# A change to a kernel

A Trainium2 kernel in Tile. Each change is traced through the code before it is run; then its result is given, and at the end why.

## The inputs

From the reference program:

~~~python
D_MODEL = 2048
BATCH = 1
SEQ = 256
DEPTH = 1
MEM_TOKENS = 256
HEAD_DIM = 64
N_Q_HEADS = 16
N_KV_HEADS = 4
Q_PER_KV = N_Q_HEADS // N_KV_HEADS
ATTN_WIDTH = N_Q_HEADS * HEAD_DIM
KV_WIDTH = N_KV_HEADS * HEAD_DIM
WINDOW = 128
BLOCK = 128
ROPE_THETA = 10000.0
CONV_WIDTH = 1024
CONV_K = 3
X_HEADS = 4
X_HEAD_DIM = 128
X_WIDTH = X_HEADS * X_HEAD_DIM
FFN_HIDDEN = -(-(8 * D_MODEL) // (3 * 256)) * 256
EPS = 1e-6
IN_SIZES = (ATTN_WIDTH, KV_WIDTH, KV_WIDTH, CONV_WIDTH, CONV_WIDTH, CONV_WIDTH, D_MODEL, D_MODEL)
IN_WIDTH = ATTN_WIDTH + 2 * KV_WIDTH + 3 * CONV_WIDTH + 2 * D_MODEL
kernel_name = "hybrid_gated_swa_shortconv_xattn_block"
_drawn_inputs = setup_inputs
def setup_inputs(seed: int = 0) -> dict:
    key = jax.random.key(seed)
    ks = jax.random.split(key, 20)
    f32 = jnp.float32
    def w(k, shape, fan_in):
        return jax.random.normal(k, shape, f32) * (fan_in ** -0.5)
    def gain(k, shape):
        return 1.0 + 0.01 * jax.random.normal(k, shape, f32)
    return {
        "x": jax.random.normal(ks[0], (BATCH, SEQ, D_MODEL), f32),
        "mem": jax.random.normal(ks[1], (BATCH, MEM_TOKENS, D_MODEL), f32),
        "g_mix": gain(ks[2], (DEPTH, D_MODEL)),
        "w_in": w(ks[3], (DEPTH, D_MODEL, IN_WIDTH), D_MODEL),
        "conv_w": w(ks[4], (DEPTH, CONV_K, CONV_WIDTH), CONV_K),
        "attn_sinks": 0.5 * jax.random.normal(ks[5], (DEPTH, N_Q_HEADS), f32),
        "w_attn_proj": w(ks[6], (DEPTH, ATTN_WIDTH, D_MODEL), ATTN_WIDTH),
        "w_conv_proj": w(ks[7], (DEPTH, CONV_WIDTH, D_MODEL), CONV_WIDTH),
        "w_mix_out": w(ks[8], (DEPTH, D_MODEL, D_MODEL), D_MODEL),
        "g_xattn": gain(ks[9], (DEPTH, D_MODEL)),
        "g_mem": gain(ks[10], (DEPTH, D_MODEL)),
        "w_xq": w(ks[11], (DEPTH, D_MODEL, X_WIDTH), D_MODEL),
        "w_xkv": w(ks[12], (DEPTH, D_MODEL, 2 * X_WIDTH), D_MODEL),
        "w_xo": w(ks[13], (DEPTH, X_WIDTH, D_MODEL), X_WIDTH),
        "g_ffn": gain(ks[14], (DEPTH, D_MODEL)),
        "w_ffn_in": w(ks[15], (DEPTH, D_MODEL, 2 * FFN_HIDDEN), D_MODEL),
        "w_ffn_out": w(ks[16], (DEPTH, FFN_HIDDEN, D_MODEL), FFN_HIDDEN),
        "g_final": gain(ks[17], (D_MODEL,)),
    }
def setup_inputs(seed=0):
    import zlib
    import numpy as np
    out = dict(_drawn_inputs(seed))
    spreads = {}
    factors = {'g_mix': 5.835,
     'attn_sinks': 200.0,
     'g_xattn': 64.0,
     'g_mem': 64.0,
     'g_ffn': 200.0,
     'g_final': 179.84}
    for name, (base, spread) in spreads.items():
        noise = np.random.default_rng([zlib.crc32(name.encode()), seed]).standard_normal(out[name].shape)
        drawn = base * np.exp(spread * noise) if base else spread * noise
        out[name] = __import__('jax').numpy.asarray(drawn.astype(out[name].dtype))
    for name, factor in factors.items():
        out[name] = (out[name] * factor).astype(out[name].dtype)
    return out
~~~

## The kernel

This version passes the check below.

~~~python
from contextlib import ExitStack, nullcontext
import numpy as np
import concourse.bass as bass
import concourse.tile as tile
from concourse import mybir
from concourse.masks import make_identity
from concourse._compat import with_exitstack
F32 = mybir.dt.float32
F32R = mybir.dt.float32r
AF = mybir.ActivationFunctionType
ALU = mybir.AluOpType
AX = mybir.AxisListType
PSUM = bass.MemoryType.PSUM
P = 128
D = 2048
T = 256
NT = T // P
KD = D // P
HD = 64
NH = 16
NKV = 4
AW = NH * HD
KVW = NKV * HD
CW = 1024
KC = CW // P
XH = 4
XHD = 128
XW = XH * XHD
FF = 5632
KF = FF // P
EPS = 1e-6
C = 512
NK = 2
NEG = -3.0e38
@with_exitstack
def hybrid_block(ctx, tc, a, out):
    nc = tc.nc
    const = ctx.enter_context(tc.tile_pool(name="const", bufs=1))
    xp = ctx.enter_context(tc.tile_pool(name="xp", bufs=1))
    wp = ctx.enter_context(tc.tile_pool(name="wp", bufs=2))
    sp = ctx.enter_context(tc.tile_pool(name="sp", bufs=3))
    tiny = ctx.enter_context(tc.tile_pool(name="tiny", bufs=4))
    acc = ctx.enter_context(tc.tile_pool(name="acc", bufs=5, space=PSUM))
    tps = ctx.enter_context(tc.tile_pool(name="tps", bufs=3, space=PSUM))
    def split(hi, lo, src):
        nc.scalar.copy(hi, src)
        nc.vector.tensor_tensor(out=lo, in0=src, in1=hi.bitcast(F32), op=ALU.subtract)
    def rows_kp(W):
        v = W.rearrange("(k p) n -> p k n", p=P)
        return lambda k0, n: v[:, k0:k0 + n, :]
    def rows_pk(W, m):
        v = W.rearrange("(c p k) n -> c p k n", p=P, k=m)
        return lambda k0, n: v[k0 // m][:, k0 % m:k0 % m + n, :]
    pending = []
    def weights(W, kt, c0, cols, hooks, lead=0):
        tiles = list(range(lead)) + list(range(lead, kt, NK))
        for i, k0 in enumerate(tiles):
            for f in (hooks or {}).get(k0, ()):
                f()
            if i:
                for _ in range(-(-len(pending) // min(len(tiles) - i, C // P))):
                    next(pending.pop(0), None)
            n = 1 if k0 < lead else min(NK, kt - k0)
            raw = wp.tile([P, NK, C], F32, tag="raw", name="raw", bufs=5)
            nc.sync.dma_start(raw[:, :n, :cols], W(k0, n)[:, :, c0:c0 + cols])
            hi = wp.tile([P, NK, C], F32R, tag="whi", name="whi", bufs=3)
            lo = wp.tile([P, NK, C], F32R, tag="wlo", name="wlo", bufs=3)
            split(hi[:, :n, :cols], lo[:, :n, :cols], raw[:, :n, :cols])
            yield k0, n, hi, lo
    def gemm_ft(W, kt, X, c0, evac, cols=C, hooks=None):
        nm = cols // P
        ps = [acc.tile([P, C], F32, tag="acc", name="acc") for _ in range(nm)]
        for k0, n, hi, lo in weights(W, kt, c0, cols, hooks):
            for m in range(nm):
                ms = slice(m * P, (m + 1) * P)
                for k in range(n):
                    kk = k0 + k
                    nc.tensor.matmul(
                        ps[m], lhsT=hi[:, k, ms], rhs=X[:, kk].rearrange("p s t -> p (s t)"),
                        start=(kk == 0), stop=False,
                    )
                    nc.tensor.matmul(
                        ps[m][:, :T], lhsT=lo[:, k, ms], rhs=X[:, kk, 0, :],
                        start=False, stop=(kk == kt - 1),
                    )
        steps = []
        for m in range(nm):
            t2 = sp.tile([P, T], F32, tag="half", name="half")
            nc.scalar.copy(t2, ps[m][:, T:])
            steps.append(evac(m, ps[m][:, :T], t2))
            next(steps[-1])
        pending.extend(steps)
    def gemm_tf(W, kt, X, c0, evac, cols=C, hooks=None, last=1, lead=0, head=1):
        ps = [acc.tile([P, C], F32, tag="acc", name="acc") for _ in range(NT)]
        def part(t, k0, n, hi, lo):
            tsl = slice(t * P, (t + 1) * P)
            o = ps[t][:, :cols]
            for k in range(n):
                kk = k0 + k
                xh, xl = X[:, kk, 0, tsl], X[:, kk, 1, tsl]
                nc.tensor.matmul(o, lhsT=xh, rhs=hi[:, k, :cols], start=(kk == 0), stop=False)
                nc.tensor.matmul(o, lhsT=xh, rhs=lo[:, k, :cols], start=False, stop=False)
                nc.tensor.matmul(o, lhsT=xl, rhs=hi[:, k, :cols], start=False, stop=(kk == kt - 1))
        held = []
        for i, wt in enumerate(weights(W, kt, c0, cols, hooks, lead)):
            held.append(wt)
            if i + 1 < head or kt - NK * last < wt[0] + wt[1] < kt:
                continue
            end = held[-1][0] + held[-1][1] == kt
            with tc.manual_schedule(engines={mybir.EngineType.PE}) if end and last > 1 else nullcontext():
                for t in range(NT):
                    for w in held:
                        part(t, *w)
                    if end:
                        evac(t, ps[t][:, :cols])
            held = []
    def add(out_, p0, p1):
        nc.vector.tensor_tensor(out=out_, in0=p0, in1=p1, op=ALU.add)
    ident = const.tile([P, P], F32, name="ident")
    make_identity(nc, ident)
    warm = const.tile([P, 1], F32, name="warm")
    nc.gpsimd.memset(warm, 0.0)
    nc.scalar.activation(warm, warm, AF.Square)
    mhalf = const.tile([P, NT], F32, name="mhalf")
    nc.gpsimd.memset(mhalf, -0.5)
    ones = const.tile([P, P], F32, name="ones")
    nc.gpsimd.memset(ones, 1.0)
    def gain(n, m):
        o = const.tile([P, KD], F32, name=n)
        if m == KD:
            nc.sync.dma_start(o, a[n][0].rearrange("(p k) -> p k", k=m))
        else:
            nc.sync.dma_start(o.rearrange("p (c k) -> p c k", k=m), a[n][0].rearrange("(c p k) -> p c k", p=P, k=m))
        return o
    g_mix = gain("g_mix", KD)
    heat = tps.tile([P, C], F32, tag="tp", name="heat")
    for i in range(32):
        nc.tensor.matmul(heat[:, :P], lhsT=ident, rhs=ident, start=True, stop=True)
    mask = const.tile([P, 2, P], F32, name="mask")
    nc.gpsimd.memset(mask, 0.0)
    nc.gpsimd.affine_select(
        out=mask[:, 1, :], in_=mask[:, 1, :], compare_op=ALU.is_ge, fill=NEG,
        base=0, pattern=[[-1, P]], channel_multiplier=1,
    )
    nc.gpsimd.affine_select(
        out=mask[:, 0, :], in_=mask[:, 0, :], compare_op=ALU.is_gt, fill=NEG,
        base=0, pattern=[[1, P]], channel_multiplier=-1,
    )
    def sumsq(src, ss):
        junk = sp.tile([P, C], F32, tag="junk", name="junk", bufs=1)
        nc.scalar.activation(junk, src, AF.Square, accum_out=ss)
    def rstd_sum(ss):
        s1 = tiny.tile([P, NT], F32, tag="s1sum", name="s1sum")
        nc.vector.tensor_reduce(s1, ss, axis=AX.X, op=ALU.add)
        return rstd_from(s1)
    def rstd_from(ss):
        n = ss.shape[1]
        ms = tiny.tile([P, n], F32, tag=f"ms{n}", name="ms")
        nc.vector.tensor_scalar(ms, ss, 1.0 / D, EPS, op0=ALU.mult, op1=ALU.add)
        r = tiny.tile([P, n], F32, tag=f"rstd{n}", name="rstd")
        nc.gpsimd.tensor_tensor(out=r, in0=ms, in1=mhalf[:, :n], op=ALU.pow)
        return r
    Q = 32
    NJ = T // Q
    sel = const.tile([P, Q], F32, name="sel")
    nc.gpsimd.tensor_tensor(out=sel, in0=ident[:, 0:Q], in1=ident[:, Q:2 * Q], op=ALU.add)
    for i in (2, 3):
        nc.gpsimd.tensor_tensor(out=sel, in0=sel, in1=ident[:, i * Q:(i + 1) * Q], op=ALU.add)
    def feat(stage, m, k0, n, kx, g, X, j0=0, nj=NJ):
        nt = nj * Q
        xt = sp.tile([P, n, nt], F32, tag="xt", name="xt", bufs=2)
        v = stage.rearrange("p j (a k) -> p k j a", k=m)
        for k in range(n):
            nc.vector.transpose(xt[:, k, :].rearrange("p (j b) -> p j b", b=Q), v[:, k0 + k, j0:j0 + nj, :])
        high_low([xt[:, k, :] for k in range(n)], kx, g, X, slice(j0 * Q, j0 * Q + nt))
    def high_low(srcs, kx, g, X, tsl=slice(0, T)):
        for k, src in enumerate(srcs):
            gk = g[:, kx + k:kx + k + 1]
            xh, xl = X[:, kx + k, 0, tsl], X[:, kx + k, 1, tsl]
            nc.scalar.activation(xh, src, AF.Copy, scale=gk)
            nc.vector.scalar_tensor_tensor(
                out=xl, in0=src, scalar=gk, in1=xh.bitcast(F32), op0=ALU.mult, op1=ALU.subtract)
    def stage_in(stage, src, i, j0=0, nj=NJ, eng=nc.sync):
        v = src.rearrange("(j b) (i f) -> i b j f", b=Q, i=P // Q)
        eng.dma_start(stage[Q * i:Q * (i + 1), j0:j0 + nj, :], v[i][:, j0:j0 + nj, :])
    def stage_rms(stage, name):
        ss = tiny.tile([P, NJ], F32, tag="ssj", name="ssj")
        for j in range(NJ):
            sumsq(stage[:, j, :], ss[:, j:j + 1])
        z = sp.tile([P, NJ, Q], F32, tag="rw", name="z", bufs=2)
        nc.vector.tensor_tensor(
            out=z, in0=ss.unsqueeze(2).broadcast_to([P, NJ, Q]), in1=sel.unsqueeze(1).broadcast_to([P, NJ, Q]),
            op=ALU.mult)
        ps = tps.tile([P, T], F32, tag="tp", name="ssp")
        nc.tensor.matmul(ps, lhsT=ones, rhs=z.rearrange("p j b -> p (j b)"), start=True, stop=True)
        w = sp.tile([P, NT, P], F32, tag="rw", name="w", bufs=2)
        nc.vector.tensor_tensor(
            out=w, in0=ps.rearrange("p (t n) -> p t n", n=P), in1=ident.unsqueeze(1).broadcast_to([P, NT, P]),
            op=ALU.mult)
        s1 = tiny.tile([P, NT], F32, tag="s1sum", name="s1sum")
        nc.vector.tensor_reduce(s1, w, axis=AX.X, op=ALU.add)
        r = rstd_from(s1)
        return r, spread(r, name)
    def bounce(c, st, eng=nc.sync):
        hd = dp.tile([T, C], F32, tag="hd", name="hd")
        eng.dma_start(hd.rearrange("(t p) f -> p t f", p=P), h[:, :, c * C:(c + 1) * C])
        for i in range(P // Q):
            stage_in(st, hd, i, eng=eng)
    def spread(r, name):
        rB = const.tile([P, T], F32, tag="rB", name=name, bufs=2)
        tp = tps.tile([P, T], F32, tag="tp", name="tp")
        for t in range(NT):
            w = sp.tile([P, P], F32, tag="rw", name="rw", bufs=2)
            nc.vector.tensor_scalar(w, ones, r[:, t:t + 1], None, op0=ALU.mult)
            nc.tensor.transpose(tp[:, t * P:(t + 1) * P], w, ident)
        nc.vector.tensor_copy(rB, tp)
        return rB
    def scale(o, rB):
        nc.vector.tensor_tensor(out=o, in0=o, in1=rB, op=ALU.mult)
    with ExitStack() as ph:
        mp = ph.enter_context(tc.tile_pool(name="mp", bufs=1))
        ap_ = ph.enter_context(tc.tile_pool(name="ap", bufs=2))
        W = rows_pk(a["w_in"][0], KD)
        x0 = mp.tile([P, NJ, C], F32, tag="x0", name="x0")
        X1 = xp.tile([P, KD, 2, T], F32R, tag="X", name="X1")
        HJ = NJ // 2
        def x_in(th):
            for i in range(P // Q):
                stage_in(x0, a["x"][0], i, th * HJ, HJ)
        def x_feat(k0, th):
            feat(x0, KD, k0, 2, k0, g_mix, X1, th * HJ, HJ)
        first = {0: [lambda: x_in(0), lambda: x_feat(0, 0)],
                 2: [lambda: x_in(1), lambda: x_feat(2, 0), lambda: x_feat(0, 1), lambda: x_feat(2, 1)]}
        for k in range(4, KD, 2):
            first[k] = [lambda k=k: feat(x0, KD, k, 2, k, g_mix, X1)]
        q_sb = mp.tile([P, NT, AW], F32, tag="sc", name="q_sb")
        k_sb = mp.tile([P, NT, KVW], F32, tag="k_sb", name="k_sb")
        v_sb = mp.tile([P, NT, KVW], F32, tag="v_sb", name="v_sb")
        def evac_q(c):
            def evac(t, p):
                if not r0:
                    r0.extend(stage_rms(x0, "r0B"))
                nc.scalar.activation(q_sb[:, t, c * C:(c + 1) * C], p, AF.Copy, scale=r0[0][:, t:t + 1])
            return evac
        r0 = []
        gemm_tf(W, KD, X1, 0, evac_q(0), hooks=first, lead=2, head=3)
        NR = 3 * KC
        rows = const.tile([NR, P], F32, name="rows")
        nc.sync.dma_start(rows, a["conv_w"][0].rearrange("j (r c) -> (j r) c", c=P))
        cols_ps = tps.tile([P, C], F32, tag="tp", name="cols_ps")
        nc.tensor.transpose(cols_ps[:, :NR], rows, ident[:NR, :NR])
        colv = const.tile([P, NR], F32, name="colv")
        nc.vector.tensor_copy(colv, cols_ps[:, :NR])
        rope = const.tile([P, NT, 2, HD // 2], F32, name="rope")
        nc.sync.dma_start(rope, a["rope_table"].rearrange("(t p) s d -> p t s d", p=P))
        sink = const.tile([P, NH], F32, name="sink")
        nc.sync.dma_start(sink, a["attn_sinks"].broadcast_to([P, NH]))
        g_x, g_mem, g_ffn = gain("g_xattn", C // P), gain("g_mem", KD), gain("g_ffn", C // P)
        gemm_tf(W, KD, X1, C, evac_q(1))
        def evac_kv(t, p):
            nc.scalar.activation(k_sb[:, t, :], p[:, :KVW], AF.Copy, scale=r0[0][:, t:t + 1])
            nc.scalar.activation(v_sb[:, t, :], p[:, KVW:], AF.Copy, scale=r0[0][:, t:t + 1])
        gemm_tf(W, KD, X1, AW, evac_kv)
        sa = mp.tile([P, KD, T], F32, tag="sa", name="sa")
        def rotary(s_sb, nh):
            for t in range(NT):
              for h0 in range(0, nh, 8):
                n8 = min(8, nh - h0)
                v = s_sb[:, t, h0 * HD:(h0 + n8) * HD].rearrange("p (h s d) -> p h s d", s=2, d=HD // 2)
                x1, x2 = v[:, :, 0, :], v[:, :, 1, :]
                cs = rope[:, t:t + 1, 0, :].broadcast_to([P, n8, HD // 2])
                sn = rope[:, t:t + 1, 1, :].broadcast_to([P, n8, HD // 2])
                tm = [sa[:, i, :].rearrange("p (h d) -> p h d", d=HD // 2)[:, :n8, :] for i in range(4)]
                tt = nc.gpsimd.tensor_tensor
                tt(out=tm[0], in0=x1, in1=cs, op=ALU.mult)
                tt(out=tm[1], in0=x2, in1=sn, op=ALU.mult)
                tt(out=tm[2], in0=x2, in1=cs, op=ALU.mult)
                tt(out=tm[3], in0=x1, in1=sn, op=ALU.mult)
                tt(out=x1, in0=tm[0], in1=tm[1], op=ALU.subtract)
                tt(out=x2, in0=tm[2], in1=tm[3], op=ALU.add)
        rotary(k_sb, NKV)
        rotary(q_sb, NH)
        yc = mp.tile([P, KC, 2, T], F32R, tag="yc", name="yc")
        for c in range(CW // C):
            zts = []
            def evac_z(m, p0, p1, zts=zts):
                if not zts:
                    zts.append(mp.tile([P, C // P, T], F32, tag="zt", name="zt"))
                zt = zts[0]
                add(zt[:, m, :], p0, p1)
                yield
                scale(zt[:, m, :], r0[1])
                scale(zt[:, m, :], r0[1])
            gemm_ft(W, KD, X1, AW + 2 * KVW + c * C, evac_z)
            def evac_c(m, p0, p1, c=c, zts=zts):
                zt = zts[0]
                cz = mp.tile([P, T + 2], F32, tag="cz", name="cz", bufs=4)
                nc.vector.memset(cz[:, 0:2], 0.0)
                add(cz[:, 2:], p0, p1)
                yield
                nc.vector.tensor_tensor(out=cz[:, 2:], in0=cz[:, 2:], in1=zt[:, m, :], op=ALU.mult)
                mm = c * (C // P) + m
                w = [colv[:, j * KC + mm:j * KC + mm + 1] for j in range(3)]
                y = zt[:, m, :]
                nc.vector.tensor_scalar(y, cz[:, 0:T], w[0], None, op0=ALU.mult)
                for j in (1, 2):
                    nc.vector.scalar_tensor_tensor(
                        out=y, in0=cz[:, j:j + T], scalar=w[j], in1=y, op0=ALU.mult, op1=ALU.add)
            gemm_ft(W, KD, X1, AW + 2 * KVW + 2 * CW + c * C, evac_c)
            def evac_b(m, p0, p1, c=c, zts=zts):
                zt = zts[0]
                mm = c * (C // P) + m
                s = sp.tile([P, T], F32, tag="s1", name="s1", bufs=4)
                add(s, p0, p1)
                yield
                scale(s, r0[1])
                nc.vector.tensor_tensor(out=s, in0=s, in1=zt[:, m, :], op=ALU.mult)
                split(yc[:, mm, 0, :], yc[:, mm, 1, :], s)
            gemm_ft(W, KD, X1, AW + 2 * KVW + CW + c * C, evac_b)
        qT = mp.tile([P, NH // 2, T], F32, tag="qT", name="qT")
        kT = mp.tile([P, 2, NKV // 2, T], F32, tag="kT", name="kT")
        ks_sb = mp.tile([P, NT, KVW], F32, tag="ks_sb", name="ks_sb")
        oT = mp.tile([P, AW // P, 2, T], F32R, tag="x0", name="oT")
        def qk_T():
            kv = k_sb.rearrange("p t (a b d) -> p t a b d", b=2, d=HD)
            kw = ks_sb.rearrange("p t (a b d) -> p t a b d", b=2, d=HD)
            for b in range(2):
                nc.gpsimd.tensor_copy(kw[:, :, :, b, :], kv[:, :, :, 1 - b, :])
            for sw, src in enumerate((k_sb, ks_sb)):
                tp = tps.tile([P, 2, T], F32, tag="tp", name="tp")
                for i in range(2):
                    for t in range(NT):
                        nc.tensor.transpose(tp[:, i, t * P:(t + 1) * P], src[:, t, i * P:(i + 1) * P], ident)
                nc.vector.tensor_copy(kT[:, sw], tp)
            for i in range(0, NH // 2, 2):
                tp = tps.tile([P, 2, T], F32, tag="tp", name="tp")
                for j in range(2):
                    for t in range(NT):
                        nc.tensor.transpose(
                            tp[:, j, t * P:(t + 1) * P], q_sb[:, t, (i + j) * P:(i + j + 1) * P], ident)
                nc.vector.tensor_copy(qT[:, i:i + 2, :], tp)
        pr = {}
        def scores(g):
            kv = g
            p_sb = ap_.tile([P, 4, 3, P], F32, tag="p_sb", name="p_sb")
            mx = tiny.tile([P, 2, 4], F32, tag="mx", name="mx")
            for t in range(NT):
                nk = t + 1
                sps = [tps.tile([P, 2, nk, P], F32, tag="tp", name="sps") for _ in range(2)]
                for j in range(2):
                    for par in range(2):
                        b = 64 * par
                        sw = 0 if par == kv % 2 else 1
                        hh = 4 * kv + 2 * j + par
                        nc.tensor.matmul(
                            sps[par][:, j].rearrange("p a b -> p (a b)"),
                            lhsT=qT[b:b + 64, hh // 2, t * P:(t + 1) * P],
                            rhs=kT[b:b + 64, sw, kv // 2, 0:nk * P],
                            start=True, stop=True,
                        )
                for par in range(2):
                    for j in range(2):
                        nc.vector.scalar_tensor_tensor(
                            out=p_sb[:, 2 * j + par, t:2 * t + 1, :], in0=sps[par][:, j], scalar=HD ** -0.5,
                            in1=mask[:, 2 - nk:2, :], op0=ALU.mult, op1=ALU.add)
                nc.vector.tensor_reduce(
                    mx[:, t, :], p_sb[:, :, t:2 * t + 1, :].rearrange("p j a b -> p j (a b)"),
                    axis=AX.X, op=ALU.max)
            skb = sink[:, 4 * kv:4 * kv + 4].unsqueeze(1).broadcast_to([P, 2, 4])
            nm = tiny.tile([P, 2, 4], F32, tag="nm", name="nm")
            nc.vector.tensor_tensor(out=mx, in0=mx, in1=skb, op=ALU.max)
            nc.vector.tensor_scalar(nm, mx, -1.0, None, op0=ALU.mult)
            es = tiny.tile([P, 2, 4], F32, tag="es", name="es")
            nc.vector.tensor_tensor(out=es, in0=skb, in1=mx, op=ALU.subtract)
            nc.scalar.activation(es, es, AF.Exp)
            sm = tiny.tile([P, 2, 4], F32, tag="sm", name="sm")
            for t in range(NT):
                for j in range(4):
                    blk = p_sb[:, j, t:2 * t + 1, :]
                    nc.scalar.activation(blk, blk, AF.Exp, bias=nm[:, t, j:j + 1], accum_out=sm[:, t, j:j + 1])
            nc.vector.tensor_tensor(out=sm, in0=sm, in1=es, op=ALU.add)
            nc.vector.reciprocal(sm, sm)
            for t in range(NT):
                for j in range(4):
                    blk = p_sb[:, j, t:2 * t + 1, :]
                    nc.vector.tensor_scalar(blk, blk, sm[:, t, j:j + 1], None, op0=ALU.mult)
            pr[g] = p_sb
        pT = {}
        def probs_T(g):
            p_sb = pr.pop(g)
            pt = ap_.tile([P, 3, 4, P], F32, tag="pt", name="pt", bufs=1)
            for b in range(3):
                tp = tps.tile([P, 4, P], F32, tag="tp", name="tp")
                for j in range(4):
                    nc.tensor.transpose(tp[:, j, :], p_sb[:, j, b, :], ident)
                nc.scalar.copy(pt[:, b], tp)
            pT[g] = pt
        def values(g):
            pt = pT.pop(g)
            vs = slice(g * HD, (g + 1) * HD)
            for t in range(NT):
                ops = tps.tile([P, 2, P], F32, tag="tp", name="ops")
                for par in range(2):
                    for kb in range(t + 1):
                        nc.tensor.matmul(
                            ops[64 * par:64 * par + 64],
                            lhsT=v_sb[:, kb, vs], rhs=pt[:, t + kb, par::2, :],
                            start=(kb == 0), stop=(kb == t),
                        )
                sl = slice(t * P, (t + 1) * P)
                split(oT[:, 2 * g:2 * g + 2, 0, sl], oT[:, 2 * g:2 * g + 2, 1, sl], ops)
        sc = mp.tile([P, KD, T], F32, tag="sc", name="sc")
        steps = {
            0: [qk_T], 1: [lambda: scores(0)], 2: [lambda: probs_T(0), lambda: scores(1)],
            3: [lambda: values(0), lambda: probs_T(1), lambda: scores(2)],
            4: [lambda: values(1), lambda: probs_T(2), lambda: scores(3)],
            5: [lambda: values(2), lambda: probs_T(3)], 6: [lambda: values(3)],
        }
        i = 0
        for dst, base in ((sa, AW + 2 * KVW + 3 * CW), (sc, AW + 2 * KVW + 3 * CW + D)):
            for c in range(D // C):
                hooks = {4 * j + 2: [f] for j, f in enumerate(steps.get(i, ()))}
                i += 1
                def evac_g(m, p0, p1, c=c, dst=dst):
                    o = dst[:, c * (C // P) + m, :]
                    add(o, p0, p1)
                    yield
                    scale(o, r0[1])
                    nc.scalar.activation(o, o, AF.Sigmoid)
                gemm_ft(W, KD, X1, base + c * C, evac_g, hooks=hooks)
        MG = xp.tile([P, KD, 2, T], F32R, tag="X", name="MG")
        for c in range(D // C):
            def evac_a(m, p0, p1, c=c):
                mm = c * (C // P) + m
                s = sp.tile([P, T], F32, tag="s1", name="s1", bufs=4)
                add(s, p0, p1)
                yield
                nc.vector.tensor_tensor(out=sa[:, mm, :], in0=s, in1=sa[:, mm, :], op=ALU.mult)
            def evac_m(m, p0, p1, c=c):
                mm = c * (C // P) + m
                s = sp.tile([P, T], F32, tag="s1", name="s1", bufs=4)
                add(s, p0, p1)
                yield
                nc.vector.tensor_tensor(out=s, in0=s, in1=sc[:, mm, :], op=ALU.mult)
                nc.vector.tensor_tensor(out=s, in0=s, in1=sa[:, mm, :], op=ALU.add)
                split(MG[:, mm, 0, :], MG[:, mm, 1, :], s)
            gemm_ft(rows_kp(a["w_attn_proj"][0]), AW // P, oT, c * C, evac_a)
            gemm_ft(rows_kp(a["w_conv_proj"][0]), KC, yc, c * C, evac_m)
        while pending:
            next(pending.pop(0), None)
    def residual(c, ss, r=None):
        def evac(t, p):
            o = h[:, t, c * C:(c + 1) * C]
            if r is None:
                nc.vector.tensor_tensor(out=o, in0=p, in1=o, op=ALU.add)
            else:
                nc.vector.scalar_tensor_tensor(
                    out=o, in0=p, scalar=r[:, t:t + 1], in1=o, op0=ALU.mult, op1=ALU.add)
            sumsq(o, ss[:, t, c:c + 1])
        return evac
    hp = ctx.enter_context(tc.tile_pool(name="hp", bufs=1))
    dp = ctx.enter_context(tc.tile_pool(name="dp", bufs=2, space=bass.MemoryType.DRAM))
    h = hp.tile([P, NT, D], F32, name="h")
    with ExitStack() as ph:
        cp = ph.enter_context(tc.tile_pool(name="cp", bufs=1))
        cap = ph.enter_context(tc.tile_pool(name="cap", bufs=2))
        mem = cp.tile([P, NJ, C], F32, tag="mem", name="mem")
        xv = a["x"][0].rearrange("(t p) d -> p t d", p=P)
        XM = cp.tile([P, KD, 2, T], F32R, tag="XM", name="XM")
        X2 = xp.tile([P, KD, 2, T], F32R, tag="X", name="X2")
        ss1 = tiny.tile([P, NT, D // C], F32, tag="ssc", name="ss1")
        rm, hs = [], {}
        def h_stage(c):
            hs[c] = cp.tile([P, NJ, P], F32, tag="hst", name="hst", bufs=4)
            bounce(c, hs[c])
        def h_feat(c, k, g, X):
            feat(hs[c], C // P, k, 2, c * (C // P) + k, g, X)
        def mem_feat(k):
            feat(mem, KD, k, 2, k, g_mem, XM)
        for c in range(D // C):
            hooks = {4: [lambda: nc.gpsimd.dma_start(h[:, :, c * C:(c + 1) * C], xv[:, :, c * C:(c + 1) * C])]}
            if c < 2:
                hooks[8] = [lambda: stage_in(mem, a["mem"][0], 2 * c, eng=nc.gpsimd)]
                hooks[12] = [lambda: stage_in(mem, a["mem"][0], 2 * c + 1, eng=nc.gpsimd)]
            else:
                for i in range(4):
                    hooks[2 + 4 * i] = [lambda i=i: mem_feat((c - 2) * KD // 2 + 2 * i)]
            if c:
                hooks[4].append(lambda: h_stage(c - 1))
            if c == D // C - 1:
                hooks[4].append(lambda: rm.extend(stage_rms(mem, "rmB")))
            gemm_tf(rows_kp(a["w_mix_out"][0]), KD, MG, c * C, residual(c, ss1), hooks=hooks)
        xkT = cp.tile([P, XH, T], F32, tag="xkT", name="xkT")
        xs = cp.tile([P, NJ * C], F32, tag="mem", name="xs")
        xqT = xs[:, :XH * T].rearrange("p (h t) -> p h t", h=XH)
        xvs = xs[:, XH * T:XH * T + NT * XW].rearrange("p (t f) -> p t f", t=NT)
        xp_sb = xs[:, XH * T + NT * XW:XH * T + NT * XW + XH * NT * T].rearrange("p (h t m) -> p h t m", h=XH, t=NT)
        def evac_xk(m, p0, p1):
            add(xkT[:, m, :], p0, p1)
            yield
            scale(xkT[:, m, :], rm[1])
        hooks = {0: [lambda: h_stage(D // C - 1)]}
        for i in range(6):
            hooks[2 * i + 4] = [lambda i=i: h_feat(i // 2, i % 2 * 2, g_x, X2)]
        gemm_ft(rows_pk(a["w_xkv"][0], KD), KD, XM, 0, evac_xk, hooks=hooks)
        def evac_xq(m, p0, p1):
            add(xqT[:, m, :], p0, p1)
            yield
        HW = XW // 2
        def evac_xv(half):
            def evac(t, p):
                nc.scalar.activation(xvs[:, t, half * HW:(half + 1) * HW], p, AF.Copy, scale=rm[0][:, t:t + 1])
            return evac
        hooks = {2: [lambda: h_feat(D // C - 1, 0, g_x, X2)], 6: [lambda: h_feat(D // C - 1, 2, g_x, X2)]}
        gemm_tf(rows_pk(a["w_xkv"][0], KD), KD, XM, XW, evac_xv(0), cols=HW, hooks=hooks)
        gemm_ft(rows_pk(a["w_xq"][0], C // P), KD, X2, 0, evac_xq)
        r1 = rstd_sum(ss1)
        SC = XHD ** -0.5
        rs = tiny.tile([P, 2, NT], F32, tag="rs", name="rs")
        nc.vector.tensor_scalar(rs[:, 0, :], r1, SC, None, op0=ALU.mult)
        nc.vector.tensor_scalar(rs[:, 1, :], r1, -SC, None, op0=ALU.mult)
        mx = tiny.tile([P, XH, NT], F32, tag="xmx", name="xmx")
        sm = tiny.tile([P, XH, NT], F32, tag="xsm", name="xsm")
        pts = {}
        xo = cp.tile([P, XH, 2, T], F32R, tag="xo", name="xo")
        def xscores(hh):
            sps = tps.tile([P, NT, T], F32, tag="tp", name="sps")
            for t in range(NT):
                nc.tensor.matmul(sps[:, t], lhsT=xqT[:, hh, t * P:(t + 1) * P], rhs=xkT[:, hh, :],
                                 start=True, stop=True)
            nc.vector.tensor_reduce(mx[:, hh, :], sps, axis=AX.X, op=ALU.max)
            nc.vector.tensor_tensor(out=mx[:, hh, :], in0=mx[:, hh, :], in1=rs[:, 1, :], op=ALU.mult)
            for t in range(NT):
                nc.scalar.activation(xp_sb[:, hh, t, :], sps[:, t], AF.Exp, scale=rs[:, 0, t:t + 1],
                                     bias=mx[:, hh, t:t + 1], accum_out=sm[:, hh, t:t + 1])
            nc.vector.reciprocal(sm[:, hh, :], sm[:, hh, :])
            for t in range(NT):
                nc.vector.tensor_scalar(xp_sb[:, hh, t, :], xp_sb[:, hh, t, :], sm[:, hh, t:t + 1], None,
                                        op0=ALU.mult)
        def xprobs_T(hh):
            pt = cap.tile([P, NT, T], F32, tag="xpt", name="xpt", bufs=XH)
            tp = tps.tile([P, NT, T], F32, tag="tp", name="tp")
            for mb in range(NT):
                for t in range(NT):
                    nc.tensor.transpose(tp[:, mb, t * P:(t + 1) * P], xp_sb[:, hh, t, mb * P:(mb + 1) * P], ident)
            nc.scalar.copy(pt, tp)
            pts[hh] = pt
        def xvalues(hh):
            pt = pts[hh]
            ops = tps.tile([P, T], F32, tag="tp", name="ops")
            for mb in range(NT):
                nc.tensor.matmul(ops, lhsT=xvs[:, mb, hh * XHD:(hh + 1) * XHD], rhs=pt[:, mb, :],
                                 start=(mb == 0), stop=(mb == NT - 1))
            split(xo[:, hh, 0, :], xo[:, hh, 1, :], ops)
        hooks = {i: [lambda i=i: xscores(i // 2)] for i in range(0, 2 * XH, 2)}
        for i in range(XH):
            hooks[2 * i + 8] = [lambda i=i: xprobs_T(i)]
        hooks[12] += [lambda: xvalues(0)]
        hooks[14] += [lambda: xvalues(1)]
        gemm_tf(rows_pk(a["w_xkv"][0], KD), KD, XM, XW + HW, evac_xv(1), cols=HW, hooks=hooks)
        ss2 = tiny.tile([P, NT, D // C], F32, tag="ssc", name="ss2")
        X3 = xp.tile([P, KD, 2, T], F32R, tag="X", name="X3")
        def h_turn(c, k):
            tp = tps.tile([P, 2, T], F32, tag="tp", name="tp")
            m = C // P
            for i in range(2):
                for t in range(NT):
                    nc.tensor.transpose(
                        tp[:, i, t * P:(t + 1) * P], h[:, t, c * C + k + i:(c + 1) * C:m], ident)
            high_low([tp[:, i, :] for i in range(2)], c * m + k, g_ffn, X3)
        for c in range(D // C):
            if c:
                hooks = {0: [lambda: h_turn(c - 1, 0)], 2: [lambda: h_turn(c - 1, 2)]}
            else:
                hooks = {2: [lambda: xvalues(2), lambda: xvalues(3)]}
            gemm_tf(rows_kp(a["w_xo"][0]), XH, xo, c * C, residual(c, ss2), hooks=hooks)
    with ExitStack() as ph:
        fp = ph.enter_context(tc.tile_pool(name="fp", bufs=1))
        gT = fp.tile([P, KF, 2, T], F32R, tag="gT", name="gT")
        Wi = rows_pk(a["w_ffn_in"][0], C // P)
        r2 = []
        for c in range(FF // C):
            sts = []
            def evac_1(m, p0, p1, sts=sts):
                if not sts:
                    sts.append(fp.tile([P, C // P, T], F32, tag="st", name="st"))
                st = sts[0]
                add(st[:, m, :], p0, p1)
                yield
                if not r2:
                    r2.append(rstd_sum(ss2))
                    r2.append(spread(r2[0], "r2B"))
                scale(st[:, m, :], r2[1])
                nc.scalar.activation(st[:, m, :], st[:, m, :], AF.Silu)
            def evac_2(m, p0, p1, c=c, sts=sts):
                st = sts[0]
                mm = c * (C // P) + m
                s = sp.tile([P, T], F32, tag="s1", name="s1", bufs=4)
                add(s, p0, p1)
                yield
                nc.vector.tensor_tensor(out=s, in0=s, in1=st[:, m, :], op=ALU.mult)
                split(gT[:, mm, 0, :], gT[:, mm, 1, :], s)
            hooks = {} if c else {2: [lambda: h_turn(D // C - 1, 0)], 6: [lambda: h_turn(D // C - 1, 2)]}
            gemm_ft(Wi, KD, X3, c * C, evac_1, hooks=hooks)
            gemm_ft(Wi, KD, X3, FF + c * C, evac_2)
        ss3 = [tiny.tile([P, D // C], F32, tag=f"ss3{t}", name="ss3") for t in range(NT)]
        late = xp.tile([P, D + NT * C], F32, tag="X", name="late")
        gf = late[:, :D]
        og = [late[:, D + t * C:D + (t + 1) * C] for t in range(NT)]
        ov = out[0].rearrange("(t p) d -> p t d", p=P)
        def last_residual(c):
            def evac(t, p):
                o = h[:, t, c * C:(c + 1) * C]
                nc.vector.scalar_tensor_tensor(
                    out=o, in0=p, scalar=r2[0][:, t:t + 1], in1=o, op0=ALU.mult, op1=ALU.add)
                sumsq(o, ss3[t][:, c:c + 1])
                end = c == D // C - 1
                nc.vector.tensor_tensor(out=og[t] if end else o, in0=o, in1=gf[:, c * C:(c + 1) * C], op=ALU.mult)
                if end:
                    store(t)
            return evac
        def store(t):
            s1 = tiny.tile([P, 1], F32, tag="s13", name="s13")
            nc.vector.tensor_reduce(s1, ss3[t], axis=AX.X, op=ALU.add)
            r3 = rstd_from(s1)
            for c in range(D // C):
                o = h[:, t, c * C:(c + 1) * C]
                src = og[t] if c == D // C - 1 else o
                if c % 2:
                    nc.scalar.activation(o, src, AF.Copy, scale=r3)
                else:
                    nc.vector.tensor_scalar(o, src, r3, None, op0=ALU.mult)
                nc.sync.dma_start(ov[:, t, c * C:(c + 1) * C], o)
        for c in range(D // C):
            hooks = None if c else {8: [lambda: nc.sync.dma_start(
                gf, a["g_final"].unsqueeze(0).broadcast_to([P, D]))]}
            gemm_tf(rows_kp(a["w_ffn_out"][0]), KF, gT, c * C, last_residual(c), hooks=hooks, last=3 if c == D // C - 1 else 1)
def _rope_table():
    half = HD // 2
    inv = np.float32(10000.0) ** (-np.arange(half, dtype=np.float32) / np.float32(half))
    ang = np.arange(T, dtype=np.float32)[:, None] * inv.astype(np.float32)[None, :]
    return np.stack([np.cos(ang), np.sin(ang)], axis=1).astype(np.float32)
_INS = ["x", "mem", "g_mix", "w_in", "conv_w", "attn_sinks", "w_attn_proj", "w_conv_proj", "w_mix_out",
        "g_xattn", "g_mem", "w_xq", "w_xkv", "w_xo", "g_ffn", "w_ffn_in", "w_ffn_out", "g_final"]
def kernel(**inputs):
    import concourse.bacc as bacc
    from concourse.bass_utils import run_bass_kernel_spmd
    nc = bacc.Bacc("TRN2", target_bir_lowering=False, num_devices=1)
    arrays, aps = {}, {}
    host = {n: np.ascontiguousarray(inputs[n]) for n in _INS}
    host["rope_table"] = _rope_table()
    for n, v in host.items():
        arrays[f"in_{n}"] = v
        aps[n] = nc.dram_tensor(f"in_{n}", v.shape, mybir.dt.from_np(v.dtype), kind="ExternalInput").ap()
    out = nc.dram_tensor("out_0", (1, T, D), F32, kind="ExternalOutput").ap()
    with tile.TileContext(nc, schedule_with_timeline_sim=True) as tc:
        hybrid_block(tc, aps, out)
    r = run_bass_kernel_spmd(nc, [arrays], core_ids=[0])
    return r.results[0]["out_0"]
~~~

## The check

Each version is built for the chip and then run in the instruction-level simulator with its race detector on. The run must end, and the outputs must be finite and agree with the reference within bounds. A version can fail by a data race, a semaphore race, a deadlock, NaN or inf, wrong values, a read of memory that it has not written, or a refusal by the build. The simulator fills memory that was never written with NaN and refuses most reads of bytes that still belong to an earlier tile. Tile gives a tile its slot at its first write; tiles of one tag take their slots in the order in which the code first writes them, while other ready work may be reordered; a deadlock over slots is found when the kernel is built.

## Change 1, to the kernel above

~~~diff
--- before.py
+++ after.py
@@ -134,7 +134,7 @@
         return o
     g_mix = gain("g_mix", KD)
     heat = tps.tile([P, C], F32, tag="tp", name="heat")
-    for i in range(32):
+    for i in range(20):
         nc.tensor.matmul(heat[:, :P], lhsT=ident, rhs=ident, start=True, stop=True)
     mask = const.tile([P, 2, P], F32, name="mask")
     nc.gpsimd.memset(mask, 0.0)
@@ -229,10 +229,9 @@
                 stage_in(x0, a["x"][0], i, th * HJ, HJ)
         def x_feat(k0, th):
             feat(x0, KD, k0, 2, k0, g_mix, X1, th * HJ, HJ)
-        first = {0: [lambda: x_in(0), lambda: x_feat(0, 0)],
-                 2: [lambda: x_in(1), lambda: x_feat(2, 0), lambda: x_feat(0, 1), lambda: x_feat(2, 1)]}
-        for k in range(4, KD, 2):
-            first[k] = [lambda k=k: feat(x0, KD, k, 2, k, g_mix, X1)]
+        first = {k: [lambda k=k: feat(x0, KD, k, 2, k, g_mix, X1)] for k in range(4, KD, 2)}
+        first[0] = [lambda: x_in(0), lambda: x_feat(0, 0), lambda: x_feat(2, 0)]
+        first[1] = [lambda: x_in(1), lambda: x_feat(0, 1), lambda: x_feat(2, 1)]
         q_sb = mp.tile([P, NT, AW], F32, tag="sc", name="q_sb")
         k_sb = mp.tile([P, NT, KVW], F32, tag="k_sb", name="k_sb")
         v_sb = mp.tile([P, NT, KVW], F32, tag="v_sb", name="v_sb")
@@ -243,7 +242,7 @@
                 nc.scalar.activation(q_sb[:, t, c * C:(c + 1) * C], p, AF.Copy, scale=r0[0][:, t:t + 1])
             return evac
         r0 = []
-        gemm_tf(W, KD, X1, 0, evac_q(0), hooks=first, lead=2, head=3)
+        gemm_tf(W, KD, X1, 0, evac_q(0), hooks=first, lead=4, head=2)
         NR = 3 * KC
         rows = const.tile([NR, P], F32, name="rows")
         nc.sync.dma_start(rows, a["conv_w"][0].rearrange("j (r c) -> (j r) c", c=P))
~~~

### Trace

1. The diff, hunk by hunk.
 - Hunk 1: the `heat` loop issues 20 matmuls, not 32, into `heat[:, :P]` (tag `tp`, one PSUM bank).
 - Hunk 2: `first` is rebuilt. Keys 4, 6, ..., 14 come from a comprehension. Key 0 holds `x_in(0)`, `x_feat(0, 0)`, `x_feat(2, 0)`. Key 1 holds `x_in(1)`, `x_feat(0, 1)`, `x_feat(2, 1)`. Key 2 is gone. Buffers: `x0`, tag `xt` (2 slots), `X1`.
 - Hunk 3: the first `gemm_tf` takes `lead=4, head=2`, touching tags `raw` (5 slots), `whi` and `wlo` (3 each) and two `acc` banks.

2. Does anything read `heat`, so that 12 fewer matmuls change a value? Only the loop names it. Every trip has `start=True, stop=True` and writes the same 128 columns. `ident` comes from `make_identity` earlier, and the last writer of the slot is still a matmul before its next tenant, `cols_ps` or `ssp`. No data depends on the count.

3. Are all hook keys visited? In `weights`, `tiles = list(range(lead)) + list(range(lead, kt, NK))` gives [0,1,2,3] + [4,6,8,10,12,14], ten tiles. A key missing from this list would be skipped silently. Keys 0, 1, 4, 6, 8, 10, 12, 14 are all present. Key 1 exists because lead is above 1.

4. Widths and K coverage. `n = 1 if k0 < lead else min(NK, kt - k0)` gives n=1 for 0 to 3, then n=2 from 4 to 14, the last covering 14 and 15. Each of 0..15 appears once. The DMA reads `v[0][:, k0:k0+1, 0:512]` into `raw[:, :1, :512]`, so the shapes match. `part` loops over `range(n)` and never touches the unwritten second plane of a one-wide tile.

5. Who writes X1 before each read? Trip i=0: hook 0 loads j 0..3 of all four 32-partition groups of `x0`, then writes X1 k=0,1 and k=2,3, tokens 0..127. Since `i + 1 < head` is 1 < 2, tile 0 is held and no matmul is issued. Trip i=1: hook 1 loads j 4..7 and writes k=0..3, tokens 128..255. Now 2 < 2 is false, so the second test decides: 14 < 2 is false. Parts run for t=0 with k=0,1, then t=1 with k=0,1. All four halves have writers earlier in program order.

6. Do trips 2 and 3 lack a hook for k=2 and k=3? They read X1[:,2] and X1[:,3]. Those were written by `x_feat(2, 0)` and `x_feat(2, 1)`, because `feat` is called with n=2. At i=4, hook 4 writes k=4,5 over all 256 tokens from a fully loaded `x0`, before the matmuls. At the last trip, hook 14 writes k=14,15.

7. Can the `kt - NK * last < wt[0] + wt[1] < kt` test now withhold a tile? The ends are 1,2,3,4,6,...,16. Only 15 would satisfy 14 < e < 16, and it does not occur. The final tile ends at 16, so `end` is true and evac follows with nothing held. `last` is 1, so `nullcontext()` is used.

8. Could holding tiles exhaust slots? The most held at once is 2 against 3 slots of `whi` and `wlo`. The third tile fits without waiting on anything; the fourth waits on matmuls that already precede it. `raw` is freed by the split, and five slots hold the start. `xt`: the four half tiles each need two planes of 128 tokens, the later ones 256; two slots rotate, each freed by its own `high_low` reads. No later instruction is needed to free an earlier slot.

9. PSUM flags: `start=(kk == 0)` fires once for each of `ps[0]` and `ps[1]`, which are separate banks. `stop` falls on kk=15. The Trainium skill's PSUM page says a group's first matmul clears the bank's bits and later ones add. Order stays k ascending, so the sums keep their order.

10. Hook 1 writes the second half of `x0` while transposes may read the first half; the j ranges 0..3 and 4..7 do not overlap, and Tile tracks each. The comprehension's `lambda k=k` binds each k, and `x0`, `X1`, `g_mix` exist already. `pending` is empty here, so its loop runs zero times; the divisor min(10 - i, 4) stays at least 1. The operands of `nc.vector.transpose` keep the passing forms, half [4, 32] and full [8, 32].

11. Weighing: no fault was found. The riskiest access is the matmul read of X1 k=2,3 on trips with no hook, closed by `x_feat(2, 0)` in `first[0]` and `x_feat(2, 1)` in `first[1]`. The forecast is a pass.

Verdict before the run: it passes the check (chance of passing: 96 in 100).

### Result

The version passed the check.

## Why change 1 passed

A near version read memory that it had not written, or went out of bounds:

~~~text
RuntimeError: Attempt to read data for sbuf tensor X1_130 (id: 14) accessed memory that's uninitialized
~~~

From that version to this one:

~~~diff
--- before.py
+++ after.py
@@ -91,5 +91,5 @@
             next(steps[-1])
         pending.extend(steps)
-    def gemm_tf(W, kt, X, c0, evac, cols=C, hooks=None, last=1, lead=0):
+    def gemm_tf(W, kt, X, c0, evac, cols=C, hooks=None, last=1, lead=0, head=1):
         ps = [acc.tile([P, C], F32, tag="acc", name="acc") for _ in range(NT)]
         def part(t, k0, n, hi, lo):
@@ -103,7 +103,7 @@
                 nc.tensor.matmul(o, lhsT=xl, rhs=hi[:, k, :cols], start=False, stop=(kk == kt - 1))
         held = []
-        for wt in weights(W, kt, c0, cols, hooks, lead):
+        for i, wt in enumerate(weights(W, kt, c0, cols, hooks, lead)):
             held.append(wt)
-            if kt - NK * last < wt[0] + wt[1] < kt:
+            if i + 1 < head or kt - NK * last < wt[0] + wt[1] < kt:
                 continue
             end = held[-1][0] + held[-1][1] == kt
@@ -232,5 +232,5 @@
         first = {k: [lambda k=k: feat(x0, KD, k, 2, k, g_mix, X1)] for k in range(4, KD, 2)}
         first[0] = [lambda: x_in(0), lambda: x_feat(0, 0), lambda: x_feat(2, 0)]
-        first[2] = [lambda: x_in(1), lambda: x_feat(0, 1), lambda: x_feat(2, 1)]
+        first[1] = [lambda: x_in(1), lambda: x_feat(0, 1), lambda: x_feat(2, 1)]
         q_sb = mp.tile([P, NT, AW], F32, tag="sc", name="q_sb")
         k_sb = mp.tile([P, NT, KVW], F32, tag="k_sb", name="k_sb")
@@ -243,5 +243,5 @@
             return evac
         r0 = []
-        gemm_tf(W, KD, X1, 0, evac_q(0), hooks=first, lead=2)
+        gemm_tf(W, KD, X1, 0, evac_q(0), hooks=first, lead=4, head=2)
         NR = 3 * KC
         rows = const.tile([NR, P], F32, name="rows")
~~~

The easiest place to break is the second token half of `X1`. `part` for t=1 reads `X1[:, kk, 0, 128:256]` and the matching low part, while the key-0 hooks write only tokens 0..127 of k=0..3. Tokens 128..255 are written by `x_feat(0, 1)` and `x_feat(2, 1)`, now under `first[1]`. The line `if i + 1 < head or ...: continue` with `head=2` holds trip 0, so no matmul of this `gemm_tf` call is issued until key 1 has run; then k=0 and k=1 go out for both t. Trips 2 and 3 find k=2 and k=3 written over all 256 tokens.

The near version had no `head` and placed those hooks under `first[2]`. Its trip 0 therefore issued t=1 matmuls on k=0, and trip 1 on k=1, before any writer of that half in program order. Its message, an uninitialized read of `X1_130`, fits; the t=1 matmul of trip 0 is the likely reader, since the message names no instruction. The kernel before the change also wrote that half under key 2 but held back with `head=3`.

The deciding rule comes from the code and the stated check: Tile orders a read after writes already traced, and a matmul's read of unwritten bytes is refused. With `lead=4`, the tile list still covers k=0..15 once. No run on a chip is shown.

The trace in hindsight. The forecast was right. Step 5 decided it: `i + 1 < head` is 1 < 2 on trip 0, and hook 1 writes the second halves before the first matmul. Step 6 closes k=2 and k=3. Recounted: ten tiles, ends 1, 2, 3, 4, 6 up to 16, at most 2 tiles held against 3 slots of `whi` and `wlo`, and 12 fewer `heat` matmuls all agree with the code. The pass settles that the slots do not deadlock and that the half-filled `X1` is not read early. No step rested on left-out lines.

To carry over. When a prologue fills a tile in halves through hooks keyed by loop index, check that every key is in the visited list and that the first consuming trip comes after the hook writing the last half it reads; move the hold count and the hook key together.
